# A change to a kernel

A Trainium2 kernel in raw Bass. Each change is traced through the code before it is run; then its result is given, and at the end why.

## The inputs

From the reference program:

~~~python
D_MODEL = 1024
BATCH = 1
SEQ = 512
DEPTH = 1
DEC_BATCH = 1
DEC_SEQ = 1024
PAST_LEN = 128
D_RNN = 1280
N_LRU_BLOCKS = 8
LRU_BLOCK = D_RNN // N_LRU_BLOCKS
LRU_C = 8.0
LRU_CONV_W = 4
LRU_CONV_PAD = (2, 1)
HEAD_DIM = 128
N_HEADS = D_MODEL // HEAD_DIM
N_KV_HEADS = 2
GROUP = N_HEADS // N_KV_HEADS
WINDOW = 128
BLOCK = 128
N_BUCKETS = 32
MAX_DISTANCE = 128
Q_DIM = N_HEADS * HEAD_DIM
KV_DIM = N_KV_HEADS * HEAD_DIM
D_FF = 3 * D_MODEL
FFN_CONV_W = 3
FFN_CONV_PAD = (1, 1)
ALPHA = (2.0 * DEPTH) ** 0.25
BETA = (8.0 * DEPTH) ** -0.25
LN_EPS = 1e-5
NEG_INF = -1e30
SPLIT_SIZES = (D_RNN, D_RNN, Q_DIM, KV_DIM, KV_DIM, D_MODEL, D_MODEL)
SPLIT_IDX = tuple(sum(SPLIT_SIZES[:i + 1]) for i in range(len(SPLIT_SIZES) - 1))
D_IN = sum(SPLIT_SIZES)
V_OFF = 2 * D_RNN + Q_DIM + KV_DIM
kernel_name = "hybrid_rglru_swa_encoder"
~~~

The reference program's inputs, by name, type and shape:

~~~text
x_prompt: float32 [1, 512, 1024]
x_sample: float32 [1, 1024, 1024]
rel_table: float32 [32, 8]
w_in: float32 [1, 1024, 6144]
b_in: float32 [1, 6144]
w_lru_conv: float32 [1, 4, 1280]
b_lru_conv: float32 [1, 1280]
w_rg_a: float32 [1, 2, 8, 160, 160]
b_rg_a: float32 [1, 2, 8, 160]
w_rg_x: float32 [1, 2, 8, 160, 160]
b_rg_x: float32 [1, 2, 8, 160]
lru_lambda: float32 [1, 2, 1280]
w_lru_out: float32 [1, 1280, 1024]
attn_sink: float32 [1, 8]
w_attn_out: float32 [1, 1024, 1024]
w_o: float32 [1, 1024, 1024]
b_o: float32 [1, 1024]
ln1_g: float32 [1, 1024]
ln1_b: float32 [1, 1024]
w_up: float32 [1, 1024, 6144]
b_up: float32 [1, 6144]
w_ffn_conv: float32 [1, 3, 6144]
b_ffn_conv: float32 [1, 6144]
w_down: float32 [1, 3072, 1024]
b_down: float32 [1, 1024]
ln2_g: float32 [1, 1024]
ln2_b: float32 [1, 1024]
~~~

## The kernel

This version passes the check below. Parts that the changes do not touch are left out, as marked.

~~~python
import math
from contextlib import ExitStack, contextmanager
import numpy as np
import concourse.bass as bass
from concourse import mybir
F32 = mybir.dt.float32
F32R = mybir.dt.float32r
ALU = mybir.AluOpType
ACT = mybir.ActivationFunctionType
P = 128
D_MODEL = 1024
KD = D_MODEL // P
D_RNN = 1280
BLOCKS = 8
BLOCK_CH = D_RNN // BLOCKS
REST = BLOCK_CH - P
HALF = P // REST
RT = BLOCKS + BLOCKS // HALF
HEADS = 8
KV = 2
GROUP = HEADS // KV
# ... lines 22 to 25 left out
CH = 512
# ... lines 27 to 34 left out
SEQS = (1024, 512)
NAMES = ("x_sample", "x_prompt")
TMAX = max(SEQS)
# ... lines 38 to 54 left out
QKV_GROUP = ((0, 1, 2, 3, 1, 0), (0, 1, 0, 1, 0, 1))
# ... lines 56 to 93 left out
def build(nc, A, out):
    ctx = ExitStack()
    with ctx:
        base = 16512
        spot = [base]
        def place(name, shape, dtype=F32, at=None):
            size = int(np.prod(shape[1:])) * 4
            if at is None:
                at = spot[0]
                spot[0] = at + (size + 127) // 128 * 128
                assert spot[0] <= 229344, (name, spot[0])
            return nc.alloc_sbuf_tensor_at(name, shape, dtype, offset=at)
        def part(start):
            spot[0] = start
# ... lines 108 to 113 left out
        at_gs = spot[0]
# ... lines 115 to 123 left out
        lam_t = [small[:, 160 + 2 * RT * i:160 + 2 * RT * (i + 1)] for i in range(4)]
# ... lines 125 to 144 left out
        gelu_g = place("gelu_g", [P, TMAX])
# ... lines 146 to 149 left out
        gelu_gr = place("gelu_gr", [P, TMAX])
        sigr = [place(f"sigr{i}", [P, TMAX]) for i in range(4)]
# ... lines 152 to 156 left out
        part(turn)
        qkv = [place(f"qkv{i}", [P, TMAX]) for i in range(2)]
        QH = place("QH", [P, GROUP, TMAX], F32R)
        QL = place("QL", [P, GROUP, TMAX], F32R)
        KH = place("KH", [P, TMAX], F32R)
        KL = place("KL", [P, TMAX], F32R)
        probs = [place(f"probs{i}", [P, GROUP, BAND]) for i in range(2)]
        VH = place("VH", [P, TMAX // P, P], F32R)
        VL = place("VL", [P, TMAX // P, P], F32R)
        bias = place("bias", [P, GROUP, BAND])
        PTH = place("PTH", [P, 3, CH], F32R)
        PTL = place("PTL", [P, 3, CH], F32R)
# ... lines 169 to 174 stand in the diff
        gate_in = [[place(f"gate_in{i}", [P, TMAX]) for i in range(2)]]
        z_out = [[place(f"z_out{i}", [P, TMAX]) for i in range(2)]]
# ... lines 177 to 189 stand in the diff
        HH = place("HH", [P, FG, TMAX], F32R)
        HL = place("HL", [P, FG, TMAX], F32R)
        at_v = spot[0]
# ... lines 193 to 198 left out
        for i in range(2, 5):
            W.append(place(f"W{i}", [P, 2, D_MODEL], F32R))
# ... lines 201 to 221 left out
        ps = ctx.enter_context(nc.psum_tensor("ps", [P, 8, CH], F32))
# ... lines 223 to 228 left out
        gate_dram = [scratch(f"gate_dram{q}", (16, P, T)) for q, T in enumerate(SEQS)]
# ... lines 230 to 234 left out
        def sem(name):
            return ctx.enter_context(nc.semaphore(name))
        class PerSeq:
            every = []
            def __init__(self, name):
                self.sem = sem(name)
                PerSeq.every.append(self.sem)
            def __getitem__(self, q):
                return self.sem
        def of_each(name):
            return [sem(f"{name}_{q}") for q in range(len(SEQS))]
# ... lines 246 to 254 left out
        slab_done = sem("slab_done")
        cols_in = sem("cols_in")
        consts_in = sem("consts_in")
        consts_ready = sem("consts_ready")
# ... lines 259 to 262 left out
        exp_lam = sem("exp_lam")
# ... lines 264 to 266 left out
        x_landed = [sem(f"x_landed{i}") for i in range(KD // 2)]
# ... lines 268 to 281 left out
        q_ready = of_each("q_ready")
# ... lines 283 to 287 left out
        mix_stored = [PerSeq(f"mix_stored{i}") for i in range(2)]
# ... lines 289 to 299 left out
        pt_head = PerSeq("pt_head")
        pt_split = PerSeq("pt_split")
# ... lines 302 to 308 stand in the diff
        gate_loaded = [PerSeq(f"gate_loaded{i}") for i in range(2)]
        z_stored = [PerSeq(f"z_stored{i}") for i in range(2)]
# ... lines 311 to 357 left out
        def end_phase(eng, number, wait=True):
# ... lines 359 to 361 left out
        def chunks(T):
            return range(T // CH)
        def is_short(T):
            return 2 * T <= TMAX
        def side(buf, jj, T):
            at = (jj % 2) * T if is_short(T) else 0
            return buf[:, at:at + T]
        def side_user(h, jj, T):
            back = 2 if is_short(T) else 1
            k = HALF * h + jj - back
            return None if k < 0 else 5 * (k // HALF) + k % HALF
        REST_TILE = HALF
        order_lru = [("u", 0, REST_TILE), ("u", 0, 0), ("u", 0, 1),
# ... lines 375 to 381 stand in the diff
                     ("gates", 1, 3), ("g", 1, 3)]
        slab_at = {e: i for i, e in enumerate(order_lru)}
        proj_at = {e: i for i, e in enumerate([e for e in order_lru if e[0] != "gates"])}
        channel_at = {e[1:]: i for i, e in enumerate([e for e in order_lru if e[0] == "u"])}
        def feature_tile(h, jj):
            return BLOCKS + h if jj == REST_TILE else HALF * h + jj
        def behind_gates(h, jj):
            at = slab_at[("gates", h, jj)] + 1
            out = []
            while at < len(order_lru) and order_lru[at][0] != "gates":
                out.append(order_lru[at])
# ... lines 393 to 403 left out
        def stack_rests(eng, q, T, h, jj):
            eng.wait_ge(u_split[q], channel_at[(h, REST_TILE)] + 1)
            rows = slice(REST * jj, REST * (jj + 1))
            for n, src in enumerate((ur_head, ur_tail, ur_head)):
                eng.dma_start(u_stack[REST * n:REST * (n + 1), 0:T].bitcast(F32), src[rows, 0:T].bitcast(F32)).then_inc(stack_moved[q], 16)
        def move_rest_gates(eng, q, T, h, jj):
            eng.wait_ge(gate_evac[q], 5 * (HALF * h + jj + 1) + gate_banks(T))
# ... lines 411 to 417 left out
        def store_y(eng, q, T, h, jj):
            tile, number = feature_tile(h, jj), 5 * h + jj
            eng.wait_ge(y_ready[q], number + 2)
            eng.dma_start(yh_dram[q][tile, :, :], tau[number % 2][1][:, 0:T]).then_inc(y_stored[q], 16)
            eng.dma_start(yl_dram[q][tile, :, :], tau[number % 2][0][:, 0:T]).then_inc(y_stored[q], 16)
        with nc.Block() as block:
            @block.sync
            def _(sp):
                def load(s, slot, src, width=D_MODEL):
                    sp.wait_ge(split_done, s + 1)
                    sp.dma_start(raw[slot][:, 0:width], src).then_inc(raw_in[slot], 16)
                def save(s, slot, width=D_MODEL):
                    sp.wait_ge(split_done, s + 3)
                    sp.dma_start(w_split[s, :, :, 0:width], slabs[0][slot][:, :, 0:width].bitcast(F32)).then_inc(
                        w_saved[slot] if slot < 5 else wo_saved, 16)
                def fetch(free, s, slot, width=D_MODEL):
                    sp.wait_ge(slab_done, free)
                    sp.dma_start(slabs[1][slot][:, :, 0:width].bitcast(F32), w_split[s, :, :, 0:width]).then_inc(w_landed[slot], 16)
                def moves_of_block(q, T, h, jj):
                    if jj == 0:
# ... lines 438 to 460 stand in the diff
                def two_at_a_time(phase, array, width, width_ahead, between=lambda: None):
                    s0 = first_slab(0, phase)
                    for k in range(2):
                        load(s0 + k, k, array[k, :, :], width)
                        save(s0 + k - 2, k, width_ahead)
                        if phase == "attn" and order_lru[s0 + k - 2][0] == "gates":
                            sp.dma_start(gs_dram[blk, :, :], gs[:, :].bitcast(F32)).then_inc(gs_saved, 16)
                    between()
                    with sp.Fori(0, SLABS[phase] // 2 - 1) as i:
# ... lines 470 to 472 left out
                def load_y(q, T):
                    sp.wait_ge(y_stored[q], 32 * (RT + 1))
                    sp.wait_ge(slab_done, first_slab(q, "y_lru") + 2)
                    for i in range(BLOCKS // 2):
                        for dst, src in zip(X[q], (yh_dram, yl_dram)):
                            for k in (2 * i, 2 * i + 1):
                                sp.dma_start(dst[:, k, 0:T].bitcast(F32), src[q][k, :, :]).then_inc(y_in[i][q], 16)
                    if q:
                        for dst, src in zip(YR[q], (yh_dram, yl_dram)):
                            sp.dma_start(dst[:, :, 0:T].bitcast(F32), src[q][BLOCKS:RT, :, :].rearrange("k p t -> p k t")).then_inc(y_in[4][q], 16)
# ... lines 483 to 499 left out
                for slot in range(5):
                    sp.wait_ge(w_saved[slot], 16 * TOTAL[0][slot])
                sp.wait_ge(wo_saved, 16 * 6)
                sp.wait_ge(gs_saved, 16 * BLOCKS)
# ... lines 504 to 506 left out
                for n, (kind, h, jj) in enumerate(order_lru):
                    s = first_slab(1, "lru") + n
                    if n < 4:
                        if n == 3:
                            sp.wait_ge(x_split, 2 * KD)
# ... lines 512 to 515 left out
                    if kind == "gates":
                        blk = HALF * h + jj
                        if blk:
                            sp.wait_ge(slab_done, last_gates + 3)
                        last_gates = s
# ... lines 521 to 526 stand in the diff
                    for n in range(SLABS[phase]):
                        free = first_slab(1, phase) + n - 4 + 3
                        if (phase, n) == ("y_lru", 3):
                            load_y(1, T)
                        fetch(free, FIRST[phase] + n, slot_of(1, phase, n), width)
                        if (phase, n) in WITH:
                            k = WITH.index((phase, n))
                            sp.wait_ge(phase_end, 3 * end_of(1, "attn"))
# ... lines 535 to 538 left out
                for n in range(12):
                    if n == 1:
                        sp.wait_ge(res_taken[1], T // P - 2)
                    if n == 2:
                        sp.wait_ge(res_taken[1], T // P)
# ... lines 544 to 550 left out
            def _(pool):
                order = Order(pool, pool_step)
                pool.sem_inc(split_done, 2)
                def split(s, slot, landed, width, saves):
                    pool.wait_ge(raw_in[slot], landed)
                    pool.wait_ge(slab_done, s + 1)
# ... lines 557 to 571 left out
                if True:
                    q, T = 0, SEQS[0]
                    s0 = first_slab(q, "lru")
                    gate = 0
# ... lines 576 to 592 left out
                    for k in range(KD):
                        pool.wait_ge(raw_in[k % 2], landed(s0, k // 2, 0))
                        if k < 2:
                            pool.wait_ge(slab_done, first_slab(q, "y_lru") + SLABS["y_lru"] + 2)
# ... lines 597 to 641 left out
            def _(pe):
# ... lines 643 to 667 left out
                for q, T in enumerate(SEQS):
# ... lines 669 to 673 left out
                    def gates(h, jj):
# ... lines 675 to 921 left out
                    def down(g, first):
                        for kk in range(FG):
                            for tt in range(first):
# ... lines 925 to 930 left out
                                if tt == nt - 1:
                                    last.then_inc(slab_done, 1)
                                elif kk == FG - 1:
                                    last.then_inc(down_full[q], 1)
                        for tt in range(first, nt):
# ... lines 936 to 939 left out
                            for kk in range(FG):
                                last = down_part(g, tt, kk)
                                if tt == nt - 1:
                                    last.then_inc(slab_done, 1)
# ... lines 944 to 949 left out
                    up_half(0, 1).then_inc(slab_done, 1)
                    up_half(1, 1).then_inc(slab_done, 1)
# ... lines 952 to 970 left out
            def _(act):
                order = Order(act, act_step)
                A1 = nc.scalar.activation
# ... lines 974 to 978 left out
                def load_x(q, first=0, end=KD // 2):
                    for i in range(first, end):
                        act.dma_start(x_in[q][:, 2 * i:2 * i + 2, 0:SEQS[q]],
                                      A[f"xT{q}"][2 * i:2 * i + 2, :, :].rearrange("k p t -> p k t")).then_inc(x_landed[i], 16)
                def head_of_x(q, k):
                    act.wait_ge(x_landed[k // 2], 16 * (q + 1))
                    A1(X[q][0][:, k, 0:SEQS[q]], x_in[q][:, k, 0:SEQS[q]], ACT.Copy).then_inc(x_head_done, 1)
# ... lines 986 to 991 left out
                for q, T in enumerate(SEQS):
                    for s, n in ((proj_evac, 2), (gate_evac, gate_banks(T)), (rest_moved, 64), (y_stored, 32)):
                        act.sem_inc(s[q], n)
                    if q == 0:
# ... lines 996 to 1008 stand in the diff
                    def take_projection(e, dst, func, b):
                        n = proj_at[e]
                        act.wait_ge(slab_done, s0 + slab_at[e] + 3)
                        A1(dst, psum(n % 2, T), func, bias=b).then_inc(proj_evac[q], 1)
                    def take_channels(h, jj):
                        e, k = ("u", h, jj), HALF * h + jj
# ... lines 1015 to 1021 left out
                        if jj < REST_TILE and k >= 2:
                            act.wait_ge(input_gated[q], 5 * ((k - 2) // HALF) + (k - 2) % HALF + 1)
                        A1((ur[h] if jj == REST_TILE else u[jj % 2])[:, 0:T], u_raw[:, 0:T], ACT.Identity, scale=col("conv_w", tile),
                           bias=col("conv_b", tile)).then_inc(conv_begun[q], 1)
                    def take_gelu(h, jj):
                        last = 5 * (h - 1) + HALF if jj == REST_TILE else side_user(h, jj, T)
                        if last is not None and last >= 0:
                            act.wait_ge(y_ready[q], last + 2)
                        take_projection(("g", h, jj), gelu_gr[:, 0:T] if jj == REST_TILE else side(gelu_g, jj, T),
# ... lines 1031 to 1037 stand in the diff
                            A1(tau[n % 2][d][:, 0:T], r[d], ACT.Tanh, scale=decay_n[:, bass.ds(d * RT + tile, 1)]).then_inc(decay_done[q], 1)
# ... lines 1039 to 1045 stand in the diff
                                act.wait_ge(rest_moved[q], 64 * (HALF * h + jj + 2))
                            A1(square(d, T), r[d], ACT.Square).then_inc(decay_done[q], 1)
                    def roots(h, jj):
                        n = 5 * h + jj
                        for d in range(2):
                            act.wait_ge(q_ready[q], 2 * n + d + 1)
                            A1(tau[n % 2][d][:, 0:T], tau[n % 2][d][:, 0:T], ACT.Sqrt).then_inc(root_done[q], 1)
                    take("u", 0, REST_TILE)
                    take("u", 0, 0)
# ... lines 1055 to 1058 left out
                    if q == 0:
                        act.wait_ge(rel_saved, 16)
                        act.wait_ge(consts_ready, 2)
                    for h in range(2):
                        for jj in range(HALF):
                            blk = HALF * h + jj
                            last = side_user(h, jj, T)
                            for m in range(4):
                                act.wait_ge(gate_full[q], 4 * blk + m + 1)
                                if last is not None:
                                    act.wait_ge(scan_done[q], 2 * last + 4)
                                A1(side(sig[m], jj, T), gate_psum(5 * blk + m, T), ACT.Sigmoid,
                                   bias=col("b_gate", 8 * m + blk)).then_inc(gate_evac[q], 1)
                            act.wait_ge(slab_done, s0 + slab_at[("gates", h, jj)] + 3)
                            act.wait_ge(rest_moved[q], 64 * (blk + 1))
                            A1(sig_rest[:, 0:T], gate_psum(5 * blk + 4, T), ACT.Sigmoid,
# ... lines 1075 to 1086 stand in the diff
                            if jj < HALF - 1:
                                for e in behind_gates(h, jj):
# ... lines 1089 to 1100 stand in the diff
                        if g >= 2:
                            if (g - 2) % 6 == 0:
                                act.wait_ge(v_turned[q], (g - 2) // 6 + 1)
                            else:
                                act.wait_ge(qkv_split[q], (g - 2) // 6 * 5 + (g - 2) % 6)
                        src = psum(QKV_GROUP[kv][n], T)
                        if n >= 2:
                            A1(qkv[g % 2][:, 0:T], src, ACT.Identity, scale=SCALE,
                               bias=q_bias[:, GROUP * kv + n - 2:GROUP * kv + n - 1]).then_inc(qkv_evac[q], 1)
                        else:
                            A1(qkv[g % 2][:, 0:T], src, ACT.Identity,
# ... lines 1112 to 1119 left out
                    store_y(act, q, T, 1, REST_TILE)
# ... lines 1121 to 1124 left out
                    per_block = 2 // len(chunks(T))
                    def mix_gate(m, slab, src):
                        act.wait_ge(slab_done, slab + 3)
# ... lines 1128 to 1133 stand in the diff
                    for kv in range(KV):
                        if kv:
                            act.wait_ge(scores_out[q], GROUP * nb * kv)
                        act.wait_ge(rel_stored, 16)
                        act.dma_start(bias[:, :, :], bass.AP(rel_dram.tensor, kv * GROUP * P * RELW + P - 1,
                                                             [[RELW - 1, P], [P * RELW, GROUP], [1, BAND]])).then_inc(bias_in[q], 16)
                        for n in range(0 if kv else 2, 6):
# ... lines 1141 to 1146 stand in the diff
                            stat = small[:, sm + 24 * (blk % 2):sm + 24 * (blk % 2) + 24]
                            act.wait_ge(shift_ready[q], blk + 1)
                            for hd in range(GROUP):
                                A1(probs[blk % 2][:, hd, 0:(hi - lo) * P], probs[blk % 2][:, hd, 0:(hi - lo) * P], ACT.Exp,
                                   bias=stat[:, 4 + hd:5 + hd], accum_out=stat[:, 8 + hd:9 + hd]).then_inc(act_step, 1)
                                order.count += 1
                            A1(stat[:, 12:16], stat[:, 16:20], ACT.Exp).then_inc(exp_done[q], 1)
                        def fills(n):
                            return [MIX_AT[kv] + f for f in range(n * per_block, min(FILLS[kv], (n + 1) * per_block))]
                        def heads_of(n):
# ... lines 1157 to 1161 left out
                            for i in range(hi - lo):
                                act.wait_ge(probs_turned[q], before + i + 1)
                                A1(PTH[:, i, :], ps[:, 4 + i, :], ACT.Copy).then_inc(pt_head[q], 1)
                            for m in fills(n):
                                half = (m - MIX_AT[kv]) % per_block
# ... lines 1167 to 1181 stand in the diff
                                exps(n + 1)
                            heads_of(n)
                            for m in fills(n):
                                store_mix_gate(m)
# ... lines 1186 to 1202 stand in the diff
                                          src[q][2 * i:2 * i + 2, :, :].rearrange("k p t -> p k t")).then_inc(at_in[q], 16)
                    def sigmoid(i):
                        act.wait_ge(gate_loaded[i % 2][q], 16 * (i // 2 + 1))
                        A1(gate_in[q][i % 2][:, 0:T], gate_in[q][i % 2][:, 0:T], ACT.Sigmoid).then_inc(gate_ready[q], 1)
                    sigmoid(0)
                    for m in range(KD):
# ... lines 1209 to 1212 left out
                        load_gate(m + 2)
# ... lines 1214 to 1229 left out
                    for tt in range(4):
                        if tt % 2 == 0:
                            act.wait_ge(slab_done, s0 + 1 + tt // 2)
# ... lines 1233 to 1249 left out
                    for tt in range(nt):
# ... lines 1251 to 1255 left out
                        A1(ln_stat(tt % 4)[:, 2:3], ln_stat(tt % 4)[:, 1:2], ACT.Sqrt).then_inc(std_ready[q], 1)
# ... lines 1257 to 1264 left out
                    with act.Fori(0, NG) as g:
                        for n in range(FG):
                            for k, dst in enumerate((v_raw, g_raw)):
                                act.wait_ge(slab_done, s0 + 12 * g + 2 * n + k + 3)
# ... lines 1269 to 1300 left out
            def _(dve):
# ... lines 1302 to 1305 left out
                def tell(ins, s, value):
                    ins.then_inc(s, 1)
                    dve.wait_ge(s, value)
                def log_sigmoid_of_lambda():
                    lam = cols[:, COLS["lam"]:COLS["lam"] + 2 * RT]
                    t0, e, s, s2 = lam_t
                    order(V.tensor_scalar(t0, lam, -1.0, None, ALU.mult))
                    tell(V.tensor_tensor(t0, t0, lam, ALU.max), consts_ready, 1)
                    dve.wait_ge(exp_lam, 1)
                    order(V.tensor_scalar(s, e, 2.0, None, ALU.add))
                    order(V.reciprocal(s, s))
                    order(V.tensor_tensor(s, s, e, ALU.mult))
                    order(V.tensor_tensor(s2, s, s, ALU.mult))
                    terms = 9
                    order(V.tensor_scalar(t0, s2, 1.0 / (2 * terms + 1), None, ALU.mult))
                    for k in range(terms - 1, 0, -1):
                        order(V.scalar_tensor_tensor(out=t0, in0=t0, scalar=1.0 / (2 * k + 1), in1=s2, op0=ALU.add, op1=ALU.mult))
                    order(V.scalar_tensor_tensor(out=t0, in0=t0, scalar=1.0, in1=s, op0=ALU.add, op1=ALU.mult))
                    order(V.tensor_scalar(t0, t0, -2.0, None, ALU.mult))
                    order(V.scalar_tensor_tensor(out=t0, in0=lam, scalar=0.0, in1=t0, op0=ALU.min, op1=ALU.add))
                    order(V.tensor_scalar(decay_p, t0, 8.0, None, ALU.mult))
                    order(V.tensor_scalar(q_bias, cols[:, COLS["b_qkv"]:COLS["b_qkv"] + HEADS], SCALE, None, ALU.mult))
                    tell(V.tensor_scalar(decay_n, t0, -8.0, None, ALU.mult), consts_ready, 2)
# ... lines 1329 to 1332 left out
                for q, T in enumerate(SEQS):
# ... lines 1334 to 1343 left out
                    def convolve(h, jj):
                        number, tile = channel_at[(h, jj)], feature_tile(h, jj)
                        dst = ur[h] if jj == REST_TILE else u[jj % 2]
                        dve.wait_ge(conv_begun[q], number + 1)
                        for k in range(1, 4):
                            ins = V.scalar_tensor_tensor(out=dst[:, 0:T], in0=u_raw[:, k:k + T], scalar=col("conv_w", RT * k + tile),
                                                         in1=dst[:, 0:T], op0=ALU.mult, op1=ALU.add)
                            if k < 3:
                                order(ins)
                            else:
                                tell(ins, raw_read[q], number + 1)
                    def split_channels(h, jj):
                        src, head, tail = (ur[h], ur_head, ur_tail) if jj == REST_TILE else (u[jj % 2], u_head, u_tail)
                        order(V.tensor_copy(head[:, 0:T], src[:, 0:T]))
                        tell(V.tensor_tensor(tail[:, 0:T], src[:, 0:T], head[:, 0:T].bitcast(F32), ALU.subtract),
                             u_split[q], channel_at[(h, jj)] + 1)
                    def decay_steps(h, jj, r, i, chan):
                        n = 5 * h + jj
                        order(V.tensor_tensor(i[0], i[0], chan[:, 0:T], ALU.mult))
                        tell(V.tensor_tensor(i[1], i[1], chan[:, 0:T], ALU.mult), input_gated[q], n + 1)
                        for d in range(2):
                            dve.wait_ge(decay_done[q], 6 * n + 5 + d)
# ... lines 1366 to 1372 stand in the diff
                            dve.wait_ge(root_done[q], 2 * n + d + 1)
                            order(V.tensor_tensor(i[d], i[d], tau_j[d], ALU.mult))
# ... lines 1375 to 1416 stand in the diff
                        dve.drain()
                    for s, n in ((prod_taken, 2), (mix_split, 2), (conv_done, 2), (down_added, 1)):
                        dve.sem_inc(s[q], n)
                    nb = T // P
                    for kv in range(KV):
                        def split_values():
                            dve.wait_ge(v_turned[q], kv + 1)
                            vps = ps[:, TURN_BANK[kv]:TURN_BANK[kv] + T // CH, :].rearrange("p a b -> p (a b)")
                            vh, vl = (z[:, 0:nb, :].rearrange("p a b -> p (a b)") for z in (VH, VL))
                            order(V.tensor_copy(vh, vps))
                            tell(V.tensor_tensor(vl, vps, vh.bitcast(F32), ALU.subtract), v_split[q], kv + 1)
# ... lines 1428 to 1430 left out
                        for n in range(1, 6):
                            g = 6 * kv + n
                            hd, tl = (QH[:, n - 2, 0:T], QL[:, n - 2, 0:T]) if n >= 2 else (KH[:, 0:T], KL[:, 0:T])
                            if kv:
                                dve.wait_ge(scores_full[q], GROUP * nb)
# ... lines 1436 to 1442 left out
                        def shift(n):
# ... lines 1444 to 1451 left out
                            for hd in range(GROUP):
                                dve.wait_ge(scores_full[q], GROUP * blk + hd + 1)
# ... lines 1454 to 1460 left out
                        def normalise(n):
# ... lines 1462 to 1468 left out
                            for hd in range(GROUP):
                                ins = V.tensor_scalar(probs[blk % 2][:, hd, 0:w], probs[blk % 2][:, hd, 0:w],
                                                      stat[:, 20 + hd:21 + hd], None, ALU.mult)
                                if hd < GROUP - 1:
                                    order(ins)
                                else:
                                    tell(ins, probs_ready[q], blk + 1)
                        def tails_of(n):
# ... lines 1477 to 1479 left out
                            for i in range(hi - lo):
                                dve.wait_ge(pt_head[q], before + i + 1)
# ... lines 1482 to 1490 stand in the diff
                            normalise(n)
                            if n + 1 < nb:
# ... lines 1493 to 1496 left out
                    for m in range(KD):
                        dve.wait_ge(slab_done, s0 + m + 3)
# ... lines 1499 to 1505 left out
                    for m in range(KD):
                        mixed = gate_in[q][m % 2][:, 0:T]
                        dve.wait_ge(slab_done, s0 + m + 3)
# ... lines 1509 to 1536 left out
                    def add_residual(tt):
                        if tt < nt - 1:
                            dve.wait_ge(mixed_full[q], tt + 1)
                        else:
                            dve.wait_ge(slab_done, s0 + KD + 2)
# ... lines 1542 to 1660 left out
def kernel(**inputs):
# ... lines 1662 to 1673 left out
    gates = np.concatenate([a["w_rg_a"][0], a["w_rg_x"][0]])
# ... lines 1675 to 1681 left out
    for kv in range(KV):
# ... lines 1683 to 1725 left out
~~~

## The check

Each version is built for the chip and then run in the instruction-level simulator with its race detector on. The run must end, and the outputs must be finite and agree with the reference within bounds. A version can fail by a data race, a semaphore race, a deadlock, NaN or inf, wrong values, a read of memory that it has not written, or a refusal by the build. The simulator fills memory that was never written with NaN and refuses most reads of bytes that still belong to an earlier tile.

## Change 1, to the kernel above

~~~diff
--- before.py
+++ after.py
@@ -169,6 +169,9 @@
         AOH = [place(f"AOH{i}", [P, CH], F32R) for i in range(2)]
         AOL = [place(f"AOL{i}", [P, CH], F32R) for i in range(2)]
         mix_out = [place(f"mix_out{i}", [P, TMAX]) for i in range(2)]
+        part(at_gs)
+        AOH.append(place("AOH2", [P, CH], F32R))
+        AOL.append(place("AOL2", [P, CH], F32R))
         part(turn)
         AT = [[place(f"AT{n}", [P, KD, TMAX], F32R) for n in "HL"]]
         YR = [[place(f"YR{n}", [P, RT - BLOCKS, TMAX], F32R) for n in "HL"], narrow_yr]
@@ -177,13 +180,12 @@
         z_in = [[place(f"z_in{i}", [P, TMAX]) for i in range(2)]]
         part(turn)
         AT.append([place(f"AT{n}1", [P, KD, SEQS[1]], F32R) for n in "HL"])
-        gate_in.append([place(f"gate_in{i}1", [P, SEQS[1]]) for i in range(2)])
-        z_kept = [place(f"z_kept{m}", [P, SEQS[1]]) for m in range(4)]
+        z_kept = [place(f"z_kept{m}", [P, SEQS[1]]) for m in range(6)]
         wo = [[], [place(f"wo{k}1", [P, 2, D_MODEL], F32R) for k in range(6)]]
         part(at_gs)
-        z_kept += [place(f"z_kept{m}", [P, SEQS[1]]) for m in (4, 5)]
+        z_kept += [place(f"z_kept{m}", [P, SEQS[1]]) for m in (6, 7)]
         part(at_x + 40 * 1024)
-        z_kept += [place(f"z_kept{m}", [P, SEQS[1]]) for m in (6, 7)]
+        gate_in.append([place(f"gate_in{i}1", [P, SEQS[1]]) for i in range(2)])
         part(turn)
         acc = place("acc", [P, TMAX // P, D_MODEL])
         at_h = spot[0]
@@ -302,7 +304,7 @@
         attn_full = PerSeq("attn_full")
         ao_head = PerSeq("ao_head")
         ao_split = PerSeq("ao_split")
-        ao_stored = [PerSeq(f"ao_stored{i}") for i in range(2)]
+        ao_stored = [PerSeq(f"ao_stored{i}") for i in range(3)]
         at_in = PerSeq("at_in")
         y_in = [PerSeq(f"y_in{i}") for i in range(RT // 2)]
         gate_ready = PerSeq("gate_ready")
@@ -375,7 +377,7 @@
                      ("gates", 0, 0), ("g", 0, 0), ("u", 0, 2), ("g", 0, REST_TILE),
                      ("gates", 0, 1), ("g", 0, 1), ("u", 0, 3),
                      ("gates", 0, 2), ("g", 0, 2), ("u", 1, 0),
-                     ("gates", 0, 3), ("g", 0, 3), ("u", 1, REST_TILE), ("u", 1, 1),
+                     ("gates", 0, 3), ("u", 1, REST_TILE), ("g", 0, 3), ("u", 1, 1),
                      ("gates", 1, 0), ("g", 1, 0), ("u", 1, 2),
                      ("gates", 1, 1), ("g", 1, 1), ("u", 1, 3),
                      ("gates", 1, 2), ("g", 1, 2), ("g", 1, REST_TILE),
@@ -438,23 +440,25 @@
                         sp.wait_ge(y_ready[q], 5 * h + 1)
                     move_rest_gates(sp, q, T, h, jj)
                     stack_rests(sp, q, T, h, jj + 1)
-                    if jj:
-                        store_y(sp, q, T, h, jj - 1)
                 T = SEQS[0]
                 width_of = [GATEW if e[0] == "gates" else D_MODEL for e in order_lru]
                 for n, (kind, h, jj) in enumerate(order_lru):
+                    if kind == "gates" and jj:
+                        moves_of_block(0, T, h, jj - 1)
                     if kind == "gates":
                         load(n, n % 2, A["w_gate"][HALF * h + jj, :, :], GATEW)
                         sp.dma_start(gs_raw[:, :], A["w_gate_rest"][HALF * h + jj, :, :]).then_inc(stack_in, 16)
                     else:
                         load(n, n % 2, A["w_" + kind][feature_tile(h, jj), :, :])
+                    if n == 2:
+                        sp.wait_ge(x_landed[KD // 2 - 1], 16)
                     if n >= 2:
                         save(n - 2, n % 2, width_of[n - 2])
                         if order_lru[n - 2][0] == "gates":
                             blk = HALF * order_lru[n - 2][1] + order_lru[n - 2][2]
                             sp.dma_start(gs_dram[blk, :, :], gs[:, :].bitcast(F32)).then_inc(gs_saved, 16)
-                    if kind == "gates" and jj:
-                        moves_of_block(0, T, h, jj - 1)
+                    if kind == "gates" and jj > 1:
+                        store_y(sp, 0, T, h, jj - 2)
                     if (kind, h, jj) == ("g", 1, 0):
                         stack_rests(sp, 0, T, 1, 0)
                 blk = BLOCKS - 1
@@ -521,6 +525,8 @@
                         sp.dma_start(gs[:, :].bitcast(F32), gs_dram[blk, :, :]).then_inc(stack_in, 16)
                         if jj:
                             moves_of_block(1, T, h, jj - 1)
+                        if jj > 1:
+                            store_y(sp, 1, T, h, jj - 2)
                     if (kind, h, jj) == ("g", 1, 0):
                         stack_rests(sp, 1, T, 1, 0)
                 for phase, width in (("attn", D_MODEL), ("y_lru", SLAB), ("y_attn", D_MODEL)):
@@ -996,13 +1002,13 @@
                         for k in range(KD):
                             head_of_x(0, k)
                         act.wait_ge(cols_in, 16)
+                        act.wait_ge(consts_ready, 1)
+                        A1(lam_t[1], lam_t[0], ACT.Exp, scale=-1.0).then_inc(exp_lam, 1)
                     def make_constants():
                         act.wait_ge(rel_mm, 1)
                         A1(rel_row[:, :], ps[0:HEADS, 7, :], ACT.Copy).then_inc(rel_evac, 1)
                         act.wait_ge(rel_evac, 1)
                         act.dma_start(rel_rows[:, :], rel_row[:, :]).then_inc(rel_saved, 16)
-                        act.wait_ge(consts_ready, 1)
-                        A1(lam_t[1], lam_t[0], ACT.Exp, scale=-1.0).then_inc(exp_lam, 1)
                     def repeat_rows():
                         act.dma_start(rel_dram[:, :, :], bass.AP(rel_rows.tensor, 0, [[RELW, HEADS], [0, P], [1, RELW]])).then_inc(rel_stored, 16)
                     s0 = first_slab(q, "lru")
@@ -1031,7 +1037,7 @@
                                         ACT.Gelu_apprx_tanh, col("b_g", feature_tile(h, jj)))
                     def take(kind, h, jj):
                         take_channels(h, jj) if kind == "u" else take_gelu(h, jj)
-                    def decays(h, jj, r, between=lambda: None):
+                    def decays(h, jj, r):
                         n, tile = 5 * h + jj, feature_tile(h, jj)
                         for d in range(2):
                             act.wait_ge(y_stored[q], 32 * n)
@@ -1039,7 +1045,6 @@
                         for d in range(2):
                             act.wait_ge(decay_done[q], 6 * n + d + 1)
                             A1(r[d], r[d], ACT.Exp, scale=decay_p[:, bass.ds(d * RT + tile, 1)]).then_inc(decay_done[q], 1)
-                        between()
                         for d in range(2):
                             act.wait_ge(decay_done[q], 6 * n + d + 3)
                             if d and jj < REST_TILE and not is_short(T):
@@ -1075,12 +1080,17 @@
                                bias=col("b_gate_rest", blk)).then_inc(gate_evac[q], 1)
                             if jj == HALF - 1:
                                 move_rest_gates(act, q, T, h, jj)
+                            if h and jj == 0:
+                                roots(0, REST_TILE)
+                                store_y(act, q, T, 0, HALF - 1)
                             act.wait_ge(gate_evac[q], 5 * blk + 2 + gate_banks(T))
                             decays(h, jj, [side(r, jj, T) for r in sig[0:2]])
                             if jj == HALF - 1:
                                 store_y(act, q, T, h, jj - 1)
                             if h and jj == 0:
                                 store_y(act, q, T, 0, REST_TILE)
+                            if h == 0 and jj == HALF - 1:
+                                take("u", 1, REST_TILE)
                             roots(h, jj)
                             if q == 0 and blk == 1:
                                 repeat_rows()
@@ -1089,12 +1099,12 @@
                                     take(*e)
                         take("g", h, HALF - 1)
                         act.wait_ge(rest_moved[q], 64 * (HALF * h + HALF + 1))
-                        decays(h, REST_TILE, [r[:, 0:T] for r in sigr[0:2]],
-                               (lambda: take("u", 1, REST_TILE)) if h == 0 else (lambda: None))
-                        roots(h, REST_TILE)
-                        store_y(act, q, T, h, HALF - 1)
+                        decays(h, REST_TILE, [r[:, 0:T] for r in sigr[0:2]])
                         if h == 0:
                             take("u", 1, 1)
+                        else:
+                            roots(1, REST_TILE)
+                            store_y(act, q, T, 1, HALF - 1)
                     def evict(kv, n):
                         g = 6 * kv + n
                         act.wait_ge(slab_done, first_slab(q, "attn") + KV_AT[kv] + n + 3)
@@ -1128,6 +1138,8 @@
                         if m >= 2:
                             act.wait_ge(mix_stored[m % 2][q], 16 * (m // 2))
                         A1(mix_out[m % 2][:, 0:T], src, ACT.Identity, bias=col("b_mix", m)).then_inc(mix_taken[q], 1)
+                    def load_gate(i):
+                        act.dma_start(gate_in[q][i % 2][:, 0:T], gate_dram[q][i, :, :]).then_inc(gate_loaded[i % 2][q], 16)
                     def store_mix_gate(m):
                         act.wait_ge(mix_taken[q], m + 1)
                         act.dma_start(gate_dram[q][m, :, :], mix_out[m % 2][:, 0:T]).then_inc(mix_stored[m % 2][q], 16)
@@ -1141,6 +1153,10 @@
                             evict(kv, n)
                         mix_gate(LEAD_AT[kv], s0 + KV_AT[kv] + 6, psum(2, T))
                         store_mix_gate(LEAD_AT[kv])
+                        if q and kv:
+                            for m in range(2):
+                                act.wait_ge(mix_stored[m][q], 16)
+                                load_gate(m)
                         def exps(n):
                             lo, hi = max(0, n - 1), min(nb, n + 2)
                             blk = kv * nb + n
@@ -1167,15 +1183,15 @@
                                 mix_gate(m, s0 + FILL_AT[kv] + m - MIX_AT[kv],
                                          psum(1, T) if per_block == 1 else ps[:, 2 + half, :])
                             act.wait_ge(attn_full[q], blk + 1)
-                            if blk >= 2:
-                                act.wait_ge(ao_stored[blk % 2][q], 32 * (blk // 2))
-                            A1(AOH[blk % 2][:, :], ps[:, 7, :], ACT.Copy).then_inc(ao_head[q], 1)
+                            if blk >= 3:
+                                act.wait_ge(ao_stored[blk % 3][q], 32 * (blk // 3))
+                            A1(AOH[blk % 3][:, :], ps[:, 7, :], ACT.Copy).then_inc(ao_head[q], 1)
                         def store(n):
                             blk = kv * nb + n
                             act.wait_ge(ao_split[q], blk + 1)
                             for dst, src in ((ah_dram[q], AOH), (al_dram[q], AOL)):
                                 act.dma_start(dst[GROUP * kv:GROUP * (kv + 1), :, n * P:(n + 1) * P].rearrange("h p t -> p h t"),
-                                              src[blk % 2][:, :].bitcast(F32).rearrange("p (h t) -> p h t", h=GROUP)).then_inc(ao_stored[blk % 2][q], 16)
+                                              src[blk % 3][:, :].bitcast(F32).rearrange("p (h t) -> p h t", h=GROUP)).then_inc(ao_stored[blk % 3][q], 16)
                         exps(0)
                         for n in range(nb):
                             if n + 1 < nb:
@@ -1186,17 +1202,17 @@
                             if n:
                                 store(n - 1)
                         store(nb - 1)
+                    for k in range(3):
+                        act.wait_ge(ao_stored[k][q], 32 * ((KV * nb - k + 2) // 3))
                     for k in range(2):
-                        act.wait_ge(ao_stored[k][q], 32 * nb)
                         act.wait_ge(mix_stored[k][q], 16 * 8)
                     act.wait_ge(act_step, order.count)
                     end_phase(act, end_of(q, "attn"))
                     for dst, src in zip(YR[q], (yh_dram, yl_dram)) if q == 0 else ():
                         act.dma_start(dst[:, :, 0:T].bitcast(F32), src[q][BLOCKS:RT, :, :].rearrange("k p t -> p k t")).then_inc(y_in[4][q], 16)
-                    def load_gate(i):
-                        act.dma_start(gate_in[q][i % 2][:, 0:T], gate_dram[q][i, :, :]).then_inc(gate_loaded[i % 2][q], 16)
-                    load_gate(0)
-                    load_gate(1)
+                    if q == 0:
+                        load_gate(0)
+                        load_gate(1)
                     def load_attention(i):
                         for dst, src in zip(AT[q], (ah_dram, al_dram)):
                             act.dma_start(dst[:, 2 * i:2 * i + 2, 0:T].bitcast(F32),
@@ -1366,7 +1382,7 @@
                             tau_d = tau[n % 2][d][:, 0:T]
                             tell(V.scalar_tensor_tensor(out=tau_d, in0=square(d, T), scalar=1.0, in1=tau_d, op0=ALU.add, op1=ALU.mult),
                                  q_ready[q], 2 * n + d + 1)
-                    def recur(h, jj, r, i, gate, between=lambda: None):
+                    def recur(h, jj, r, i, gate):
                         n = 5 * h + jj
                         tau_j = [t[:, 0:T] for t in tau[n % 2]]
                         for d in range(2):
@@ -1375,42 +1391,42 @@
                             o, a, b = (z if d == 0 else z[:, ::-1] for z in (tau_j[d], r[d], i[d]))
                             tell(V.tensor_tensor_scan(o, a, b, 0.0, ALU.mult, ALU.add), scan_done[q], 2 * n + d + 3)
                         order(V.tensor_tensor(tau_j[0], tau_j[0], tau_j[1], ALU.add))
-                        between()
                         dve.wait_ge(proj_evac[q], proj_at[("g", h, jj)] + 3)
                         order(V.tensor_tensor(tau_j[0], tau_j[0], gate, ALU.mult))
                         dve.wait_ge(y_stored[q], 32 * (n + 1))
                         order(V.tensor_copy(tau_j[1].bitcast(F32R), tau_j[0]))
                         tell(V.tensor_tensor(tau_j[0].bitcast(F32R), tau_j[0], tau_j[1], ALU.subtract),
                              y_ready[q], n + 2)
-                    def begin_second_half():
-                        convolve(1, REST_TILE)
-                        split_channels(1, REST_TILE)
+                    if q == 0:
+                        log_sigmoid_of_lambda()
                     convolve(0, REST_TILE)
                     split_channels(0, REST_TILE)
                     convolve(0, 0)
                     split_channels(0, 0)
-                    if q == 0:
-                        log_sigmoid_of_lambda()
                     convolve(0, 1)
                     for h in range(2):
                         for jj in range(HALF):
                             blk = HALF * h + jj
-                            if blk < BLOCKS - 1:
+                            if blk < BLOCKS - 1 and blk != HALF:
                                 dve.wait_ge(slab_done, s0 + slab_at[("gates", h, jj)] + 3)
                                 split_channels((blk + 1) // HALF, (blk + 1) % HALF)
                             dve.wait_ge(gate_evac[q], 5 * blk + 5 + gate_banks(T) - 1)
                             r_i = [side(z, jj, T) for z in sig]
                             decay_steps(h, jj, r_i[0:2], r_i[2:4], u[jj % 2])
-                            recur(h, jj, r_i[0:2], r_i[2:4], side(gelu_g, jj, T),
-                                  begin_second_half if blk == HALF - 1 else (lambda: None))
+                            if blk == HALF - 1:
+                                convolve(1, REST_TILE)
+                                split_channels(1, REST_TILE)
+                            recur(h, jj, r_i[0:2], r_i[2:4], side(gelu_g, jj, T))
                             if jj < HALF - 1 and blk + 2 < BLOCKS:
                                 convolve((blk + 2) // HALF, (blk + 2) % HALF)
                         dve.wait_ge(rest_moved[q], 64 * (HALF * h + HALF + 1))
                         r_i = [z[:, 0:T] for z in sigr]
                         decay_steps(h, REST_TILE, r_i[0:2], r_i[2:4], ur[h])
-                        recur(h, REST_TILE, r_i[0:2], r_i[2:4], gelu_gr[:, 0:T])
                         if h == 0:
                             convolve(1, 1)
+                            dve.wait_ge(slab_done, s0 + slab_at[("gates", 1, 0)] + 3)
+                            split_channels(1, 1)
+                        recur(h, REST_TILE, r_i[0:2], r_i[2:4], gelu_gr[:, 0:T])
                     end_phase(dve, end_of(q, "lru"))
                     if q:
                         dve.wait_ge(cleared, 1)
@@ -1482,9 +1498,9 @@
                                 tell(V.tensor_tensor(PTL[:, i, :], ps[:, 4 + i, :], PTH[:, i, :].bitcast(F32), ALU.subtract),
                                      pt_split[q], before + i + 1)
                             dve.wait_ge(ao_head[q], blk + 1)
-                            if blk >= 2:
-                                dve.wait_ge(ao_stored[blk % 2][q], 32 * (blk // 2))
-                            tell(V.tensor_tensor(AOL[blk % 2][:, :], ps[:, 7, :], AOH[blk % 2][:, :].bitcast(F32), ALU.subtract),
+                            if blk >= 3:
+                                dve.wait_ge(ao_stored[blk % 3][q], 32 * (blk // 3))
+                            tell(V.tensor_tensor(AOL[blk % 3][:, :], ps[:, 7, :], AOH[blk % 3][:, :].bitcast(F32), ALU.subtract),
                                  ao_split[q], blk + 1)
                         shift(0)
                         for n in range(nb):
~~~

### Trace

1. The hunks, in order.
   - AOH2/AOL2 are placed at `at_gs`, 2 KiB each.
   - `z_kept` is renumbered. `gate_in[1]` moves to `at_x + 40 * 1024`.
   - `ao_stored` becomes three semaphores, indexed `blk % 3`.
   - `order_lru` swaps `("g", 0, 3)` and `("u", 1, REST_TILE)`.
   - On sync, `moves_of_block` goes before the gate load, and `store_y(jj-2)` goes after the save or the moves. One wait on `x_landed` is added.
   - The ACT Exp of lambda is issued earlier.
   - `decays` loses `between`. `roots(0, REST_TILE)` and the store of y(0,3) move into block (1,0).
   - `load_gate` for q=1 is issued during kv=1.
   - On DVE, the constants come first, and `convolve`/`split_channels` for (1,REST) and (1,1) move ahead of `recur`.

2. Space. For q=1, `gate_in` leaves turn with 4 KiB and `z_kept` 4 and 5 enter with 4 KiB, so `wo` keeps its offset. The two pairs at `at_gs` and `at_x + 40K` keep their 4 KiB size. AOH2+AOL2 also take 4 KiB, as the two old z_kept tiles there did. The sizes close.

3. Rotation of `ao_stored`. For nb=8, 16 blocks give 6, 5 and 5 uses, and `(16-k+2)//3` gives 6, 5, 5. For nb=4, 8 blocks give 3, 3, 2, and the formula gives 3, 3, 2. Block 3 waits for 32 on slot 0, which is block 0's two DMAs. The counts close.

4. Swapped order. ACT takes u(1,REST) after decays(0,3), then g(0,3), then u(1,1), which is the new projection order. Channel numbering is unchanged. DVE convolves (1,REST) after `decay_steps(0,3)`, and ACT issues the channel before `roots(0,3)`, so no cycle forms. `ur_head` is overwritten after `decay_done` of n=3. ACT signals that after waiting for the gates(0,3) slab, which itself consumed the last stacked rests. That closes.

5. Could the sync queue hang on y? `recur` n=1 waits `y_stored` 64, meaning y0. Sync stores y0 after moves(0,1), the load of gates(0,2) and save(8). These need the evacuation of block 1 and split 8, hence only slab 6, and none of them needs recur 1. For n=2, y1 is stored at gates(0,3), likewise. For n=3, y2 comes from ACT after decays(0,3), before its roots. For n=4, 160 needs y3, which ACT stores after `roots(0, REST_TILE)`; its `y_ready` 5 comes from recur 3. No cycle.

6. Block (1,0). DVE waits for the gates(1,0) slab before `split_channels(1, 1)`, so ACT must evacuate the first of those gates first. Its sigmoids wait `scan_done` 2*3+4=10, which is recur(0,3), already passed. Sync moves the rest of (1,0) after `y_ready` 6, which needs recur(0,REST), whose roots and y3 store now precede decays(1,0). No deadlock here.

7. What did the old place of `roots(0, REST_TILE)` protect? It waited for `q_ready` 9 and 10, the DVE reads of `square(d, T)` for n=4, before ACT went on to (1,0). Now ACT writes squares in decays(0,REST), takes u(1,1), runs the (1,0) sigmoids and writes `sig_rest[:, 0:T]`; only then do the roots wait. Does `square(1, T)` share `sig_rest`? Its definition is left out. The printed guard `if d and jj < REST_TILE and not is_short(T): act.wait_ge(rest_moved[q], 64 * (HALF * h + jj + 2))` waits for this block's move out of `sig_rest` before writing square 1, which fits a shared buffer at T=1024. For REST the same wait stands before decays.

8. The waits between those squares and the new `sig_rest` write include input_gated 4 (n=3), scan_done 10 (n=3), gate_full, slab_done of gates(1,0), and rest_moved 320. PE needs `u_split` of (1,0), made at block 3, and the stacked rests. None printed comes after `decay_steps(0, REST_TILE)`. With the shared buffer, DVE's read of square 1 for n=4 and ACT's write are unordered.

9. AOH2 at `at_gs`. The name suggests that `gs` starts there, though the placement line is left out. In q=0 the last gate is the second-last entry of `order_lru`, so sync saves it in the attention prologue: `sp.dma_start(gs_dram[blk, :, :], gs[:, :]...).then_inc(gs_saved, 16)`. The printed wait for `gs_saved` 128 is on sync, after q=0. ACT writes AOH[2] at blk=2 with waits `attn_full` 3 and no `ao_stored` wait, since 2 < 3. The `attn_full` chain passes PE, ACT and DVE, and no printed link carries that DMA's completion. The Trainium skill, DMA: Bandwidth & Descriptors, states that the full completion count is what shows that a DMA has landed. The old `z_kept` use of this space came in q=1, after the sync wait. The save's read of `gs` against the AOH2 write is therefore a second unordered pair.

10. `gate_in[1]` early load. ACT waits `mix_stored` 16 for each of m=0 and 1, so the DRAM reads follow their writes. The target lies past an X[1] of 32 KiB. Whether `x_in[1]` or YR overlaps it rests on lines left out; the old use was later. Nothing printed shows a fault.

11. Lambda. DVE signals `consts_ready` 1 before ACT's Exp; `cols_in` precedes it on ACT. DVE's own wait for the columns is in left-out lines. Both sides move to the front, with no cycle.

12. Weighing. The deadlock candidates close by counts. Two unordered overlaps remain: the q=0 `gs` save against the AOH2/AOL2 writes, and square 1 of n=4 against `sig_rest` of (1,0). Each rests on a placement left out but strongly implied by a name or a guard. The `sig_rest` pair comes first in the run. The forecast is a data race.

Verdict before the run: it fails with a data race (chance of passing: 21 in 100).

### Result

The version failed with a data race.

~~~text
RaceCondition: Single-core race (core 0)
WRITE(sig_rest_84) without proper synchronization with prior op READ(sig_rest_84) which is DVE instruction #119, but this WRITE is only synchronized with DVE instructions through #111.
Prior Instruction I-15542 : DVE TensorScalarPtr wait:S[decay_done_0]>=30 out=[dt.float32@tau01_79_set:[[1024, 128], [1, 1024]]] in=[dt.float32@sig_rest_84_set:[[1024, 128], [1, 1024]], 1, dt.float32@tau01_79_set:[[1024, 128], [1, 1024]]] op0=AluOpType.add reverse0=False op1=AluOpType.mult reverse1=False apply_transpose=False is_tensor_scalar_addr=False is_scalar_tensor_tensor=True is_tensor_tensor_scan=False negate_second_output=False  update:S[q_ready_0]++1
Current Instruction I-13273 : ACT Activation wait:S[rest_moved_0]>=320 out=[dt.float32@sig_rest_84_set:[[1024, 128], [1, 1024]]] in=[dt.float32@ps_set+2048:[[4096, 128], [1, 1024]], dt.float32@cols_49_set+126:[[422, 128], [1, 1]], 1, 0] func=ActivationFunctionType.Sigmoid  update:S[gate_evac_0]++1
~~~

## Trying a fix

Steps 7 and 8 found it: DVE #119, waiting `decay_done_0` 30, reads square 1 for n=4, while ACT's `sig_rest_84` write waits only `rest_moved_0` 320. `q_ready` 10 must precede it. Step 9's suspected AOH2/AOL2 overlap with `gs` may need `gs_saved` 128 too.

~~~diff
--- before.py
+++ after.py
@@ -1077,4 +1077,6 @@
                             act.wait_ge(slab_done, s0 + slab_at[("gates", h, jj)] + 3)
                             act.wait_ge(rest_moved[q], 64 * (blk + 1))
+                            if h and jj == 0:
+                                act.wait_ge(q_ready[q], 2 * REST_TILE + 2 * HALF - 2 * REST_TILE + 2)
                             A1(sig_rest[:, 0:T], gate_psum(5 * blk + 4, T), ACT.Sigmoid,
                                bias=col("b_gate_rest", blk)).then_inc(gate_evac[q], 1)
@@ -1186,4 +1188,6 @@
                             if blk >= 3:
                                 act.wait_ge(ao_stored[blk % 3][q], 32 * (blk // 3))
+                            if q == 0 and blk == 2:
+                                act.wait_ge(gs_saved, 16 * BLOCKS)
                             A1(AOH[blk % 3][:, :], ps[:, 7, :], ACT.Copy).then_inc(ao_head[q], 1)
                         def store(n):
~~~

`q_ready` 10 is signalled in `decay_steps(0, REST_TILE)`, before DVE waits for the gates(1,0) slab, so ACT's new wait closes no cycle. The eight `gs` saves give 128, and the last depends on no attention block; DVE's AOL2 write follows through `ao_head`. The main risk is a hidden overlap, above all the early `gate_in` load, whose placement rests on lines left out. Chance of passing: 66 in 100.

The patched version passed the check.

The pass confirms the wait for `q_ready` 10, a real cure; the patched version was not run on a chip. "waits only `rest_moved_0` 320" is false: that sigmoid also follows waits for `gate_full` and `slab_done`. The second hunk guesses at left-out lines. No run tested it alone, and it may add more order than needed. Given up is ACT's freedom to write `sig_rest` and AOH2 sooner.

## Why change 1 failed

A buffer's reader must finish before another engine overwrites it. The Trainium skill's architecture page says that engines run in parallel and that unsynchronised access to the same memory is a real hazard. Before the change, `roots(0, REST_TILE)` stood ahead of block (1,0) on ACT's queue, and its wait for `q_ready` ordered the read first. A chip could compute y from sigmoid values in place of squares; not run.

The trace in hindsight. Steps 7 and 8 decided it: they found that the moved roots had supplied the `q_ready` wait and that nothing left covered the n=4 read. They inferred the sharing of `square(1, T)` and `sig_rest` from a guard, since the definition is left out; the message confirms it.

Step 9 goes too far where it says "therefore a second unordered pair": the placement of `gs` and possible links lie in lines left out, and no run reported that race. Step 12's "Two unordered overlaps remain" goes too far with it; one was shown. The patched version holds a wait for `gs_saved`, so its pass does not tell whether that wait was needed.

The pass also settles, for the simulator, step 10's doubt about the early `load_gate` and step 11's about the columns. The recounted semaphore values in steps 3, 5, 6 and 8 hold.

To carry over. When a call that contains a wait is moved later on an engine's queue, list each write that now precedes the wait and check whether the wait protected a buffer shared under another name, such as a scratch view.
